# A change to a kernel

A Trainium2 kernel in raw Bass. Each change is traced through the code before it is run; then its result is given, and at the end why.

## The inputs

From the reference program:

~~~python
D_MODEL = 1024
BATCH = 1
SEQ = 512
DEPTH = 2
CTX_LEN = 256
GRID_W = 64
HEAD_DIM = 64
A_HEADS = 6
A_KV_HEADS = 2
B_HEADS = 6
B_KV_HEADS = 2
C_GROUPS = 4
C_GROUP_DIM = 64
A_Q = A_HEADS * HEAD_DIM
A_KV = A_KV_HEADS * HEAD_DIM
B_Q = B_HEADS * HEAD_DIM
B_KV = B_KV_HEADS * HEAD_DIM
C_WIDTH = C_GROUPS * C_GROUP_DIM
MIX_WIDTH = A_Q + B_Q + C_WIDTH
D_IN = A_Q + 2 * A_KV + B_Q + 2 * B_KV + C_WIDTH
WINDOW = 128
BLOCK = 128
D_FF = 2816
ROPE_THETA = 10000.0
NORM_EPS = 1e-6
N_MOD = 9
NEG_INF = -1e30
kernel_name = "hybrid_window_axial_fourier_macaron_dit"
_drawn_inputs = setup_inputs
def setup_inputs(seed: int = 0) -> dict:
    key = jax.random.key(seed)
    ks = jax.random.split(key, 24)
    f32 = jnp.float32
    nrm = lambda k, shape, s: jax.random.normal(k, shape, f32) * s
    gain = lambda k, shape: 1.0 + 0.02 * jax.random.normal(k, shape, f32)
    D, L = DEPTH, D_MODEL
    return {
        'x': nrm(ks[0], (BATCH, SEQ, D_MODEL), 1.0),
        'c': nrm(ks[1], (BATCH, D_MODEL), 1.0),
        'ctx': nrm(ks[2], (BATCH, CTX_LEN, D_MODEL), 1.0),
        'c_ctx': nrm(ks[3], (D_MODEL,), 1.0),
        'w_ada': nrm(ks[4], (D, L, N_MOD * L), 0.5 * L ** -0.5),
        'b_ada': nrm(ks[5], (D, N_MOD * L), 0.01),
        'g_ffn1': gain(ks[6], (D, L)),
        'g_mix': gain(ks[7], (D, L)),
        'g_ffn2': gain(ks[8], (D, L)),
        'w_in': nrm(ks[9], (D, L, D_IN), L ** -0.5),
        'g_qn': gain(ks[10], (D, HEAD_DIM)),
        'g_kn': gain(ks[11], (D, HEAD_DIM)),
        'sink': nrm(ks[12], (D, A_HEADS), 0.5),
        'w_four': nrm(ks[13], (D, C_GROUPS, C_GROUP_DIM, C_GROUP_DIM), C_GROUP_DIM ** -0.5),
        'w_out': nrm(ks[14], (D, MIX_WIDTH, L), MIX_WIDTH ** -0.5),
        'w1_gate': nrm(ks[15], (D, L, D_FF), L ** -0.5),
        'w1_up': nrm(ks[16], (D, L, D_FF), L ** -0.5),
        'w1_down': nrm(ks[17], (D, D_FF, L), D_FF ** -0.5),
        'w2_gate': nrm(ks[18], (D, L, D_FF), L ** -0.5),
        'w2_up': nrm(ks[19], (D, L, D_FF), L ** -0.5),
        'w2_down': nrm(ks[20], (D, D_FF, L), D_FF ** -0.5),
        'g_final': gain(ks[21], (L,)),
    }
def setup_inputs(seed=0):
    import zlib
    import numpy as np
    out = dict(_drawn_inputs(seed))
    spreads = {}
    factors = {'ctx': 2.857,
     'b_ada': 5.073,
     'g_ffn1': 8.0,
     'g_mix': 8.0,
     'g_ffn2': 8.0,
     'g_qn': 8.0,
     'g_kn': 8.0,
     'sink': 8.0,
     'g_final': 2.748}
    for name, (base, spread) in spreads.items():
        noise = np.random.default_rng([zlib.crc32(name.encode()), seed]).standard_normal(out[name].shape)
        drawn = base * np.exp(spread * noise) if base else spread * noise
        out[name] = __import__('jax').numpy.asarray(drawn.astype(out[name].dtype))
    for name, factor in factors.items():
        out[name] = (out[name] * factor).astype(out[name].dtype)
    return out
~~~

## The kernel

This version passes the check below. Parts that the changes do not touch are left out, as marked.

~~~python
from contextlib import ExitStack
import numpy as np
import concourse.bass as bass
from concourse import mybir
F32 = mybir.dt.float32
F32R = mybir.dt.float32r
BF16 = mybir.dt.bfloat16
ALU = mybir.AluOpType
ACT = mybir.ActivationFunctionType
AX = mybir.AxisListType
P = 128
D_MODEL, SEQ, CTX, DEPTH, D_FF = 1024, 512, 256, 2, 2816
GRID_W, HD, N_MOD = 64, 64, 9
NORM_EPS, NEG_INF, ROPE_THETA = 1e-6, -1e30, 10000.0
TOK = SEQ + CTX
KD = D_MODEL // P
NF = D_FF // P
GROUPS = 2
GF = NF // GROUPS
W_IN_TILES, W_OUT_TILES = 12, 8
FFN_TILES = 2 * NF + GROUPS * KD
SCALE = float(HD) ** -0.5
ADA_COLS = 384
ADA_UNITS = N_MOD * D_MODEL // ADA_COLS
UNITS_PER_STAGE = ADA_UNITS // 3
FIRST_UNITS = 6
UC = ADA_COLS // P
MODC = N_MOD * KD
KB, QB, KA, QA, VA, VB, UF = 0, (1, 2, 3), 4, (5, 6, 7), 8, 9, (10, 11)
ROPED = 8
P_RING, LAG = 4, 3
def w_in_width(layer, j):
    return TOK if layer < DEPTH - 1 or j in (VA, VB, KA, KB) else SEQ
def spans(width):
    return [(0, SEQ), (SEQ, TOK)] if width == TOK else [(0, SEQ)]
class Plan:
    def __init__(self):
# ... lines 38 to 41 left out
        for layer in range(DEPTH):
# ... lines 43 to 77 left out
def score_tiles(layer):
    blocks = 6 if layer < DEPTH - 1 else 4
    return [(b, kv, q, g) for b in range(2) for kv in range(2) for q in range(blocks) for g in range(3)]
def key_blocks(branch, q):
    if q >= 4:
        return []
    return list(range(max(0, q - 1), min(3, q + 1) + 1)) if branch == 0 else [0, 1, 2, 3]
def build(nc, x_t, ctx_t, c_cols, w_ada, b_ada, gains, g_final, qk_gain, sink, w_in, w_four, w_out,
# ... lines 86 to 89 left out
    with ctx:
        sem_of = {}
        def sem(name):
            sem_of[name] = ctx.enter_context(nc.semaphore(name))
            return sem_of[name]
        at = [nc.sbuf_base + 31 & ~31]
        def sb(name, shape, dt=F32, offset=None):
            size = int(np.prod(shape[1:])) * (2 if dt == BF16 else 4)
            if offset is None:
                offset = at[0]
                at[0] += size + 31 & ~31
            return nc.alloc_sbuf_tensor_at(name, shape, dt, offset=offset)
# ... lines 102 to 107 left out
        ones = sb("ones", [P, P])
        head_ones = sb("head_ones", [P, P])
        ident = sb("ident", [P, P])
# ... lines 111 to 125 left out
        vec_gate = sb("vec_gate", [P, 2, KD])
        row_max = sb("row_max", [P, 2])
        neg_max = sb("neg_max", [P, 4])
        row_sum = sb("row_sum", [P, 4])
        sink_exp = sb("sink_exp", [P, 4])
        row_tot = sb("row_tot", [P, 2])
        row_inv = sb("row_inv", [P, 4])
        acc = sb("acc", [P, TOK])
        rstd = sb("rstd", [P, TOK])
        work = at[0]
        room = nc.sbuf_usable_end - work
        ah = sb("ah", [P, GF, TOK], F32R, work)
        al = sb("al", [P, GF, TOK], F32R, work + 33792)
# ... lines 139 to 148 left out
        v2 = sb("v2", [P, 2, 6, 2 * P], F32R, work)
# ... lines 150 to 157 left out
        pos_lat = sb("pos_lat", [P, 2, 4, SEQ], F32, work + 55296)
        pos_ctx = sb("pos_ctx", [P, 2, 2, CTX], F32, work + 71680)
        v1 = sb("v1", [P, 6, 2, 2 * P], F32, work + 75776)
        four = sb("four", [P, 2, 2 * P], F32, work + 88064)
        wf = sb("wf", [P, 2, P], F32, work + 90112)
        k2 = sb("k2", [P, 2, 2, TOK], F32R, work + 12288)
        q2 = sb("q2", [P, 2, 3, TOK], F32R, work + 24576)
        prob = sb("prob", [P, P_RING, TOK], F32, work + 43008)
        pth = sb("pth", [P, 2, 6, 3 * P], F32R, work + 55296)
        ptl = sb("ptl", [P, 2, 6, 3 * P], F32R, work + 73728)
        corr = acc[:].rearrange("p (s n) -> p s n", s=2)
        osum = rstd[:].rearrange("p (s n) -> p s n", s=2)
        scratch = nc.dram_tensor("qk_parts", [8, 2, P, TOK], F32).ap()
        ring = [ctx.enter_context(nc.psum_tensor(f"ring{i}", [P, 1024], F32)) for i in range(2)]
        side = ctx.enter_context(nc.psum_tensor("side", [P, 1024], F32))
        bank = [ctx.enter_context(nc.psum_tensor(f"bank{i}", [P, 512], F32)) for i in range(2)]
# ... lines 174 to 183 left out
        ada_row_mm, ada_row_read, first_turned = sem("ada_row_mm"), sem("ada_row_read"), sem("first_turned")
        gate_ready = sem("gate_ready")
        silu_done, prod_done, ahi_done, alo_done = sem("silu_done"), sem("prod_done"), sem("ahi_done"), sem("alo_done")
        resid_done, sq_done, acc_done, ssq_ready = sem("resid_done"), sem("sq_done"), sem("acc_done"), sem("ssq_ready")
        std_done, rstd_ready, vec_ready = sem("std_done"), sem("rstd_ready"), sem("vec_ready")
        t1_ready, mod_done, x_ready = sem("t1_ready"), sem("mod_done"), sem("x_ready")
        tab_loaded, wf_zeroed, wf_loaded = sem("tab_loaded"), sem("wf_zeroed"), sem("wf_loaded")
        evac_done, four_mm, four_ready = sem("evac_done"), sem("four_mm"), sem("four_ready")
        v_turned, vhi_done, v_ready = sem("v_turned"), sem("vhi_done"), sem("v_ready")
        f1_done, v1_even, v1_odd = sem("f1_done"), sem("v1_even"), sem("v1_odd")
        f2_done = sem("f2_done")
        bn_done, bstd_done, brstd_done, unorm_done = sem("bn_done"), sem("bstd_done"), sem("brstd_done"), sem("unorm_done")
        sqh_done, rot_done, rope_done, qhi_done, qlo_done = sem("sqh_done"), sem("rot_done"), sem("rope_done"), sem("qhi_done"), sem("qlo_done")
        stored = [sem("stored_even"), sem("stored_odd")]
        stack_loaded = [sem("stack_loaded_even"), sem("stack_loaded_odd")]
        sc_done, max_done, nm_ready, exp_done = sem("sc_done"), sem("max_done"), sem("nm_ready"), sem("exp_done")
        tot_done, inv_ready, pn_ready = sem("tot_done"), sem("inv_ready"), sem("pn_ready")
        sink_exp_done = sem("sink_exp_done")
        p_turned, pth_done, pt_ready, pv_done = sem("p_turned"), sem("pth_done"), sem("pt_ready"), sem("pv_done")
        corr_done, osum_done, ohi_done, mix_ready = sem("corr_done"), sem("osum_done"), sem("ohi_done"), sem("mix_ready")
        fhi_done = sem("fhi_done")
        out_ready, out_stored = sem("out_ready"), sem("out_stored")
        CONSTS = 11
        def slot_free(eng, r, i=None, first=0):
            if r < 2:
                return
            name, value = plan.release[r - 2]
            if i is None:
                eng.wait_ge(sem_of[name], value)
            else:
                step = plan.release[r][1] - value
                assert plan.release[r][0] == name
                eng.wait_ge(sem_of[name], (i - first) * step + value)
        def tile_sizes(s):
            return ([KD] * (W_IN_TILES + W_OUT_TILES) if s["kind"] == "mix"
                    else ([KD] * 2 * GF + [GF] * KD) * GROUPS)
        NK = [nk for s in stages for nk in tile_sizes(s)]
        N_TILES = len(NK)
        def mix_counts(layer):
            before = sum(2 + len(score_tiles(l)) // 3 for l in range(layer))
            per = len(score_tiles(layer)) // 6
            return before + 2, before + 2 + per, before + 2 + 2 * per
        block = ctx.enter_context(nc.Block())
        @block.sync
        def _(sp):
            sp.dma_start(cond[:], c_cols).then_inc(const_loaded, 16)
            sp.dma_start(bias_ada[:], b_ada).then_inc(const_loaded, 16)
            for u in range(FIRST_UNITS):
                if u >= 4:
                    sp.wait_ge(ada_row_mm, u - 3)
                sp.dma_start(ada_first[u % 4][:], w_ada[u]).then_inc(ada_first_loaded[u % 4], 16)
                if u == 3:
                    sp.dma_start(h[:, :, 0:SEQ], x_t).then_inc(h_loaded, 16)
                    sp.dma_start(h[:, :, SEQ:TOK], ctx_t).then_inc(h_loaded, 16)
                    for dst, src in ((gain, gains), (gain_final, g_final), (qkg, qk_gain), (sinks, sink),
                                     (chan, dft_chan)):
                        sp.dma_start(dst[:], src).then_inc(more_loaded, 16)
            def load_w(t, slot, src, nk):
                if not isinstance(t, int) or t >= 2:
                    sp.wait_ge(wlo_ready, t - 1)
                sp.dma_start(raw[:, slot, 0:nk * P], src).then_inc(w_loaded[slot], 16)
            def load_ada(u):
                if not isinstance(u, int) or u > 0:
                    sp.wait_ge(ada_lat_done, u * KD)
                    sp.wait_ge(ada_prod_done, u * KD)
                sp.dma_start(ada_buf[:], w_ada[u + FIRST_UNITS]).then_inc(ada_loaded, 16)
            for s in stages:
                layer, n = s["layer"], s["n"]
                if s["kind"] == "mix":
                    load_w(s["t"], 0, w_in[layer, 0], KD)
                    load_w(s["t"] + 1, 1, w_in[layer, 1], KD)
                    sp.wait_ge(x_ready, KD * (n + 1))
                    sp.dma_start(rope_tab[:], rope).then_inc(tab_loaded, 16)
                    sp.dma_start(pos_lat[:], dft_lat).then_inc(tab_loaded, 16)
                    sp.dma_start(pos_ctx[:], dft_ctx).then_inc(tab_loaded, 16)
                    sp.wait_ge(wf_zeroed, layer + 1)
                    for g in range(4):
                        a = HD * (g % 2)
                        sp.dma_start(wf[a:a + HD, g // 2, a:a + HD], w_four[layer, g]).then_inc(wf_loaded, 16)
                    def store(q):
                        width = w_in_width(layer, q)
                        sp.wait_ge(qlo_done, 8 * layer + q + 1)
                        sp.dma_start(scratch[q, 0, :, 0:width], qkh[:, q % 2, 0:width].bitcast(F32)).then_inc(stored[q % 2], 16)
                        sp.dma_start(scratch[q, 1, :, 0:width], qkl[:, q % 2, 0:width].bitcast(F32)).then_inc(stored[q % 2], 16)
                    def load_stack(z):
# ... lines 269 to 274 left out
                        if z >= 2:
                            sp.wait_ge(sc_done, s["scores"] + len(s["tiles"]) // 4 * (z - 1))
                        rows = slice(kv * HD, kv * HD + HD)
                        for half in range(2):
                            part = slice(half * HD, half * HD + HD)
                            sp.dma_start(k2[part, slot, :, :].bitcast(F32),
                                         scratch[KA if branch == 0 else KB, :, rows, :].rearrange("x p c -> p x c")).then_inc(stack_loaded[slot], 16)
                            sp.dma_start(q2[part, slot, :, 0:width].bitcast(F32),
                                         scratch[chunks, half, rows, 0:width].rearrange("g p c -> p g c")).then_inc(stack_loaded[slot], 16)
                    for j in range(2, W_IN_TILES):
                        load_w(s["t"] + j, j % 2, w_in[layer, j], KD)
                        if 5 <= j:
                            store(j - 5)
                    load_w(s["t"] + 12, 0, w_out[layer, 0], KD)
                    store(7)
                    load_stack(0)
                    load_stack(1)
                    load_w(s["t"] + 13, 1, w_out[layer, 1], KD)
# ... lines 293 to 328 left out
        def _(pool):
# ... lines 330 to 347 left out
            def ada_ctx(u):
                for k in range(1, KD):
                    pool.wait_ge(ada_prod_done, u * KD + k + 1)
                    if k == 1:
                        if not isinstance(u, int) or u > 0:
                            pool.wait_ge(ada_turned, u)
                        pool.tensor_tensor(ada_acc[:, 1], ada_tmp[:, 0], ada_tmp[:, 1], ALU.add).then_inc(ada_ctx_done, 2)
                    else:
                        pool.wait_ge(ada_ctx_done, u * KD + k)
                        pool.tensor_tensor(ada_acc[:, 1], ada_acc[:, 1], ada_tmp[:, k % 2], ALU.add).then_inc(ada_ctx_done, 1)
            def sum_squares(n, width):
                for d in range(KD - 1):
                    pool.wait_ge(sq_done, KD * n + d + 1)
                    if d == 0:
                        if n > 0:
                            pool.wait_ge(ssq_ready, n)
                        pool.tensor_copy(acc[:, 0:width], sq[:, 0, 0:width]).then_inc(acc_done, 1)
                    else:
                        pool.wait_ge(acc_done, (KD - 1) * n + d)
                        pool.tensor_tensor(acc[:, 0:width], acc[:, 0:width], sq[:, d % 2, 0:width], ALU.add).then_inc(acc_done, 1)
            sum_squares(0, TOK)
            for s in stages:
                layer, n, ow = s["layer"], s["n"], s["out_width"]
                if s["kind"] == "mix":
                    pool.wait_ge(x_ready, KD * (n + 1))
                    pool.memset(wf[:], 0.0).then_inc(wf_zeroed, 1)
                    pool.wait_ge(tab_loaded, 48 * (layer + 1))
                    for q in range(8):
                        g, sl, width = 8 * layer + q, q % 2, w_in_width(layer, q)
                        pool.wait_ge(rot_done, g + 1)
                        if q >= 2:
                            pool.wait_ge(qlo_done, g - 1)
                        if width == TOK:
                            pool.tensor_copy(roped[:, sl, SEQ:TOK], un[:, sl, SEQ:TOK])
                        pool.tensor_tensor(rot[:, sl], rot[:, sl], rope_tab[:, 1], ALU.mult).then_inc(rope_done, 1)
                        pool.wait_ge(rope_done, 2 * g + 1)
                        pool.tensor_tensor(roped[:, sl, 0:SEQ], rot[:, sl], ucos[:, sl], ALU.add).then_inc(rope_done, 1)
                    for i, (b, kv, q, g) in enumerate(s["tiles"]):
                        si = s["scores"] + i
                        lo = SEQ - P * len(key_blocks(b, q))
                        pool.wait_ge(inv_ready, si + 1)
                        pool.tensor_scalar(prob[:, i % P_RING, lo:TOK], prob[:, i % P_RING, lo:TOK], row_inv[:, i % 4:i % 4 + 1], None,
                                           ALU.mult).then_inc(pn_ready, 1)
                    sum_squares(n + 1, ow)
                    continue
                for g in range(GROUPS):
                    u0, nu = plan.ada.get((n, g), (0, 0))
                    if nu:
                        if u0 == 0:
# ... lines 397 to 400 left out
        def act_w_in(act, s, split_hi):
# ... lines 402 to 404 left out
            def round_qk(q):
                width = w_in_width(layer, q)
                act.wait_ge(rope_done, 2 * (q0 + q) + 2)
                if q0 + q >= 2:
                    act.wait_ge(stored[q % 2], 32 * ((q0 + q) // 2))
                act.activation(qkh[:, q % 2, 0:width], roped[:, q % 2, 0:width], ACT.Copy).then_inc(qhi_done, 1)
            def head_std(j):
                width = w_in_width(layer, j)
                act.wait_ge(bn_done, 4 * layer + j - KB + 1)
                if 4 * layer + j - KB >= 1:
                    act.wait_ge(unorm_done, 4 * layer + j - KB)
                act.activation(rstd[:, 0:width], side[:, 0:width], ACT.Sqrt, bias=eps[:], scale=1.0 / HD).then_inc(bstd_done, 1)
            def round_values(b):
                for half, (a, n_) in enumerate(((0, 4), (4, 2))):
                    act.wait_ge(v_turned, 4 * layer + 2 * b + half + 1)
                    for kv, col in ((0, 0), (1, 3 * HD)):
                        last = act.activation(v2[:, b, a:a + n_, col:col + HD],
                                              bank[half][:, 0:n_ * P].rearrange("p (n f) -> p n f", f=P)[:, :, kv * HD:kv * HD + HD], ACT.Copy)
                    last.then_inc(vhi_done, 1)
# ... lines 424 to 452 left out
        def act_fourier(act, layer):
            for blk in (0, 2, 4):
                act.wait_ge(f1_done, 6 * layer + blk + 1)
                act.activation(v1[:, blk].rearrange("p c n -> p (c n)"), bank[0][:, 0:4 * P], ACT.Copy).then_inc(v1_even, 1)
            for c in range(2):
                wd = w_in_width(layer, UF[0])
                act.wait_ge(f2_done, 2 * layer + c + 1)
                act.activation(xh[:, 6 + c, 0:wd], side[:, 0:wd], ACT.Copy).then_inc(fhi_done, 1)
        @block.scalar
        def _(act):
            def split_hi(t, slot, nk):
                if isinstance(t, int):
                    act.wait_ge(w_loaded[slot], 16 * (t // 2 + 1))
                else:
                    act.wait_ge(w_loaded[slot], (t + (2 - slot)) * 8)
                if not isinstance(t, int) or t >= 2:
                    act.wait_ge(mm_done, t - 1)
                act.activation(whi[:, slot, 0:nk * P], raw[:, slot, 0:nk * P], ACT.Copy).then_inc(whi_ready, 1)
            def ada_products(u, ks):
                if ks[0] == 0:
                    act.wait_ge(ada_loaded, (u + 1) * 16)
                for k in ks:
                    if not isinstance(u, int) or u * KD + k >= 2:
                        act.wait_ge(ada_ctx_done, u * KD + (k - 1))
                    act.activation(ada_tmp[:, k % 2], ada_buf[:, k], ACT.Copy, scale=scond[:, 1, k:k + 1]).then_inc(ada_prod_done, 1)
            def square(n, d, width):
                if d >= 2:
                    act.wait_ge(acc_done, (KD - 1) * n + d - 1)
                act.activation(sq[:, d % 2, 0:width], h[:, d, 0:width], ACT.Square).then_inc(sq_done, 1)
# ... lines 482 to 514 left out
            for s in stages:
                layer, n, width, ow = s["layer"], s["n"], s["width"], s["out_width"]
                t = s["t"]
                if s["kind"] == "mix":
                    act_w_in(act, s, split_hi)
                    tiles = s["tiles"]
                    for i in range(len(tiles) + LAG + 6):
                        if i == 2:
                            act_fourier(act, layer)
                        if i < len(tiles):
# ... lines 525 to 532 left out
                            act.activation(prob[:, i % P_RING, lo:TOK], ring[(s["r"] + W_IN_TILES + i) % 2][:, lo:TOK], ACT.Exp,
                                           bias=neg_max[:, i % 4:i % 4 + 1], scale=SCALE,
                                           accum_out=row_sum[:, i % 4:i % 4 + 1]).then_inc(exp_done, 1)
                            if b == 0:
                                sc = 6 * layer + 3 * kv + g
# ... lines 538 to 540 left out
                        if 0 <= j < len(tiles):
                            b, kv, q, g = tiles[j]
                            sj, tr = s["scores"] + j, (s["scores"] + j) // 3
                            nb = len(key_blocks(b, q)) + 2
                            act.wait_ge(p_turned, sj + 1)
                            if g == 0 and j // 3 >= 2:
                                act.wait_ge(pv_done, tr - 1)
                            act.activation(pth[:, j // 3 % 2, 0:nb, g * P:(g + 1) * P],
                                           side[:, 0:nb * P].rearrange("p (n q) -> p n q", q=P), ACT.Copy).then_inc(pth_done, 1)
                        k = i - LAG - 4
                        if k >= 0 and k % 3 == 0 and k // 3 < len(tiles) // 3:
                            b, kv, q, g = tiles[k]
                            tr = s["scores"] // 3 + k // 3
                            here, there = slice(kv * HD, kv * HD + HD), slice((1 - kv) * HD, (1 - kv) * HD + HD)
                            act.wait_ge(pv_done, tr + 1)
                            act.activation(corr[here, k // 3 % 2], bank[k // 3 % 2][there, 0:3 * P], ACT.Copy).then_inc(corr_done, 1)
                        k = i - LAG - 5
                        if k >= 0 and k % 3 == 0 and k // 3 < len(tiles) // 3:
                            b, kv, q, g = tiles[k]
                            tr = s["scores"] // 3 + k // 3
                            here = slice(kv * HD, kv * HD + HD)
                            act.wait_ge(osum_done, tr + 1)
                            act.activation(xh[here, 3 * b:3 * b + 3, q * P:(q + 1) * P],
                                           osum[here, k // 3 % 2].rearrange("p (g q) -> p g q", q=P), ACT.Copy).then_inc(ohi_done, 1)
                    act.preload_act_table(ACT.Sqrt)
                    for d in range(W_OUT_TILES):
# ... lines 567 to 572 left out
                for g in range(GROUPS):
                    p0 = s["pairs"] + g * GF
                    def pair(tt, f, pi, nk_next, split=True, u=None):
                        if split:
                            split_hi(tt + 1, 1, KD)
# ... lines 578 to 620 left out
        def dve_w_in(dve, s, split_lo):
            layer, t = s["layer"], s["t"]
            e0, q0 = W_IN_TILES * layer, 8 * layer
            def head_norm_rope(j):
                sl, width = j % 2, w_in_width(layer, j)
                if j < KA:
                    b = 4 * layer + j - KB
                    dve.wait_ge(bstd_done, b + 1)
                    dve.reciprocal(rstd[:, 0:width], rstd[:, 0:width]).then_inc(brstd_done, 1)
                    dve.wait_ge(brstd_done, b + 1)
                    kq = 2 * layer + (1 if j == KB else 0)
                    dve.scalar_tensor_tensor(out=un[:, sl, 0:width], in0=un[:, sl, 0:width], scalar=qkg[:, kq:kq + 1],
                                             in1=rstd[:, 0:width], op0=ALU.mult, op1=ALU.mult).then_inc(unorm_done, 1)
                    dve.wait_ge(unorm_done, b + 1)
                dve.wait_ge(evac_done, e0 + j + 1)
                if j == 0:
                    dve.wait_ge(tab_loaded, 48 * (layer + 1))
                dve.stream_shuffle(rot[:, sl], un[:, sl, 0:SEQ], [i ^ 16 for i in range(32)])
                dve.tensor_tensor(ucos[:, sl], un[:, sl, 0:SEQ], rope_tab[:, 0], ALU.mult).then_inc(rot_done, 1)
            def rest_qk(q):
                width = w_in_width(layer, q)
                dve.wait_ge(qhi_done, q0 + q + 1)
                dve.tensor_tensor(qkl[:, q % 2, 0:width], roped[:, q % 2, 0:width], qkh[:, q % 2, 0:width].bitcast(F32),
                                  ALU.subtract).then_inc(qlo_done, 1)
            def rest_values(b):
                for half, (a, n_) in enumerate(((0, 4), (4, 2))):
                    dve.wait_ge(vhi_done, 4 * layer + 2 * b + half + 1)
                    for kv, hi, lo in ((0, 0, HD), (1, 3 * HD, 2 * HD)):
                        last = dve.tensor_tensor(
                            v2[:, b, a:a + n_, lo:lo + HD],
                            bank[half][:, 0:n_ * P].rearrange("p (n f) -> p n f", f=P)[:, :, kv * HD:kv * HD + HD],
                            v2[:, b, a:a + n_, hi:hi + HD].bitcast(F32), ALU.subtract)
                    last.then_inc(v_ready, 1)
# ... lines 654 to 663 left out
        def dve_fourier(dve, layer):
            for blk in (1, 3, 5):
                dve.wait_ge(f1_done, 6 * layer + blk + 1)
                dve.tensor_copy(v1[:, blk].rearrange("p c n -> p (c n)"), bank[1][:, 0:4 * P]).then_inc(v1_odd, 1)
            for c in range(2):
                wd = w_in_width(layer, UF[0])
                dve.wait_ge(fhi_done, 2 * layer + c + 1)
                dve.tensor_tensor(xl[:, 6 + c, 0:wd], side[:, 0:wd], xh[:, 6 + c, 0:wd].bitcast(F32), ALU.subtract).then_inc(mix_ready, 1)
        def dve_attention(dve, s):
            layer, tiles = s["layer"], s["tiles"]
            sinks_before = len(tiles) // 2 and sum(len(score_tiles(l)) // 2 for l in range(layer))
            for i in range(len(tiles) + LAG + 6):
                if i == 2:
                    dve_fourier(dve, layer)
                if i < len(tiles):
# ... lines 679 to 681 left out
                    dve.wait_ge(sc_done, si + 1)
                    dve.reduce_max(row_max[:, i % 2:i % 2 + 1], ring[(s["r"] + W_IN_TILES + i) % 2][:, lo:TOK], AX.X).then_inc(max_done, 1)
                    dve.wait_ge(max_done, si + 1)
                    m, nm = row_max[:, i % 2:i % 2 + 1], neg_max[:, i % 4:i % 4 + 1]
                    if b == 0:
                        if i == 0:
                            dve.wait_ge(sink_ready, 1)
                        sc = 6 * layer + 3 * kv + g
                        dve.tensor_scalar(nm, m, sinks8[:, sc:sc + 1], -SCALE, ALU.max, ALU.mult).then_inc(nm_ready, 1)
                    else:
                        dve.tensor_scalar(nm, m, -SCALE, None, ALU.mult).then_inc(nm_ready, 1)
                j = i - 1
                if 0 <= j < len(tiles):
                    b, kv, q, g = tiles[j]
                    sj = s["scores"] + j
                    tot = row_sum[:, j % 4:j % 4 + 1]
                    dve.wait_ge(exp_done, sj + 1)
                    if b == 0:
                        dve.wait_ge(sink_exp_done, sinks_before + j + 1)
                        dve.tensor_tensor(row_tot[:, j % 2:j % 2 + 1], tot, sink_exp[:, j % 4:j % 4 + 1], ALU.add).then_inc(tot_done, 1)
                        dve.wait_ge(tot_done, sinks_before + j + 1)
                        tot = row_tot[:, j % 2:j % 2 + 1]
                    dve.reciprocal(row_inv[:, j % 4:j % 4 + 1], tot).then_inc(inv_ready, 1)
                j = i - LAG
                if 0 <= j < len(tiles):
                    b, kv, q, g = tiles[j]
                    sj = s["scores"] + j
                    nb = len(key_blocks(b, q)) + 2
                    dve.wait_ge(pth_done, sj + 1)
                    part = slice(g * P, (g + 1) * P)
                    dve.tensor_tensor(ptl[:, j // 3 % 2, 0:nb, part], side[:, 0:nb * P].rearrange("p (n q) -> p n q", q=P),
                                      pth[:, j // 3 % 2, 0:nb, part].bitcast(F32), ALU.subtract).then_inc(pt_ready, 1)
                k = i - LAG - 4
                if k >= 0 and k % 3 == 0 and k // 3 < len(tiles) // 3:
                    b, kv, q, g = tiles[k]
                    tr = s["scores"] // 3 + k // 3
                    here = slice(kv * HD, kv * HD + HD)
                    dve.wait_ge(corr_done, tr + 1)
                    dve.tensor_tensor(osum[here, k // 3 % 2], bank[k // 3 % 2][here, 0:3 * P], corr[here, k // 3 % 2],
                                      ALU.add).then_inc(osum_done, 1)
                k = i - LAG - 5
                if k >= 0 and k % 3 == 0 and k // 3 < len(tiles) // 3:
                    b, kv, q, g = tiles[k]
                    tr = s["scores"] // 3 + k // 3
                    here, cols = slice(kv * HD, kv * HD + HD), slice(q * P, (q + 1) * P)
                    dve.wait_ge(ohi_done, tr + 1)
                    dve.tensor_tensor(xl[here, 3 * b:3 * b + 3, cols], osum[here, k // 3 % 2].rearrange("p (g q) -> p g q", q=P),
                                      xh[here, 3 * b:3 * b + 3, cols].bitcast(F32), ALU.subtract).then_inc(mix_ready, 1)
        @block.vector
        def _(dve):
            def split_lo(t, slot, nk):
                dve.wait_ge(whi_ready, t + 1)
                dve.tensor_tensor(wlo[:, slot, 0:nk * P], raw[:, slot, 0:nk * P], whi[:, slot, 0:nk * P].bitcast(F32),
                                  ALU.subtract).then_inc(wlo_ready, 1)
            def ada_lat(u, ks):
                for k in ks:
                    if k == 0:
                        dve.wait_ge(ada_loaded, (u + 1) * 16)
                        if not isinstance(u, int) or u > 0:
                            dve.wait_ge(ada_turned, u)
                        dve.tensor_scalar(ada_acc[:, 0], ada_buf[:, 0], scond[:, 0, 0:1], None, ALU.mult).then_inc(ada_lat_done, 1)
                    else:
                        dve.wait_ge(ada_lat_done, u * KD + k)
                        dve.scalar_tensor_tensor(out=ada_acc[:, 0], in0=ada_buf[:, k], scalar=scond[:, 0, k:k + 1],
                                                 in1=ada_acc[:, 0], op0=ALU.mult, op1=ALU.add).then_inc(ada_lat_done, 1)
            def ada_reduce(u):
                dve.wait_ge(ada_turned, u + 1)
                for c in range(2):
                    dve.tensor_reduce(ada_sum[:, c], bank[c][:, 0:ADA_COLS].rearrange("p (n k) -> p n k", k=P), AX.X,
                                      ALU.add).then_inc(ada_red_done, 1)
                dve.wait_ge(ada_red_done, u * 4 + 4)
                for c in range(2):
                    cols = bass.ds((u + FIRST_UNITS) * UC, UC)
                    dve.tensor_tensor(modv[:, c, cols], ada_sum[:, c], bias_ada[:, cols], ALU.add).then_inc(ada_red_done, 1)
            def gates(n, layer, stage, units, gate_scale):
                dve.wait_ge(ada_red_done, 2 + 4 * (units - FIRST_UNITS))
                if n > 0:
                    dve.wait_ge(resid_done, stages[n]["resid"])
                col = MODC * layer + 3 * KD * stage
                for c in range(2):
                    dve.tensor_scalar(vec_gate[:, c], modv[:, c, col + 2 * KD:col + 3 * KD], gate_scale, None,
                                      ALU.mult).then_inc(gate_ready, 1)
                dve.wait_ge(gate_ready, 2 * (n + 1))
# ... lines 765 to 799 left out
            def residual(t_done, d, slot, width):
                dve.wait_ge(mm_done, t_done)
                for c, (a, b) in enumerate(spans(width)):
                    last = dve.scalar_tensor_tensor(out=h[:, d, a:b], in0=ring[slot][:, a:b], scalar=vec_gate[:, c, d:d + 1],
                                                    in1=h[:, d, a:b], op0=ALU.mult, op1=ALU.add)
                last.then_inc(resid_done, 1)
# ... lines 806 to 868 left out
        def pe_mixer(pe, s, product, product_pair):
            layer, n, t, r, tiles = s["layer"], s["n"], s["t"], s["r"], s["tiles"]
# ... lines 871 to 873 left out
            def head_squares(j):
                b, width = 4 * layer + j - KB, w_in_width(layer, j)
                pe.wait_ge(evac_done, e0 + j + 1)
                if j > KB:
                    pe.wait_ge(bstd_done, b)
                for a, c in spans(width):
                    last = pe.matmul(side[:, a:c], head_ones[:], acc[:, a:c], start=True, stop=True)
                last.then_inc(bn_done, 1)
            def turn_values(b):
                pe.wait_ge(evac_done, e0 + VA + b + 1)
                for half, (a, n_) in enumerate(((0, 4), (4, 2))):
                    if b == 1:
                        pe.wait_ge(v_ready, 4 * layer + half + 1)
                    elif half == 0:
                        pe.wait_ge(four_ready, layer + 1)
                    for m in range(n_):
                        last = pe.transpose(bank[half][:, m * P:(m + 1) * P], un[:, b, (a + m) * P:(a + m + 1) * P], ident[:])
                    last.then_inc(v_turned, 1)
            def fourier():
                for blk in range(6):
# ... lines 894 to 900 left out
                    for c in range(2):
                        last = pe.matmul(bank[blk % 2][:, c * 2 * P:(c + 1) * 2 * P], uf[:, c, src * P:(src + 1) * P], four[:, c],
                                         start=True, stop=True)
                    last.then_inc(f1_done, 1)
                pe.wait_ge(v1_even, 3 * layer + 3)
                pe.wait_ge(v1_odd, 3 * layer + 3)
                pe.wait_ge(tab_loaded, 48 * (layer + 1))
                for c in range(2):
                    if c == 1:
                        pe.wait_ge(mix_ready, mix_counts(layer)[0] - 1)
                    for tab, b0, nb, (lo, hi) in ((pos_lat, 0, 4, (0, SEQ)), (pos_ctx, 4, 2, (SEQ, TOK)))[:2 if blocks == 6 else 1]:
                        for m in range(nb):
                            for part in range(2):
# ... lines 914 to 964 left out
                last.then_inc(sc_done, 1)
            def turn_probs(i):
                b, kv, q, g = tiles[i]
                si = s["scores"] + i
                nb = len(key_blocks(b, q)) + 2
                lo = TOK - nb * P
                pe.wait_ge(pn_ready, si + 1)
                if i >= 1:
                    pe.wait_ge(pt_ready, si)
                else:
                    pe.wait_ge(mix_ready, mix_counts(layer)[0])
                for m in range(nb):
                    last = pe.transpose(side[:, m * P:(m + 1) * P], prob[:, i % P_RING, lo + m * P:lo + (m + 1) * P], ident[:])
                last.then_inc(p_turned, 1)
            def weigh_values(k):
                b, kv, q, g = tiles[3 * k]
                tr = s["scores"] // 3 + k
                keys = key_blocks(b, q) + [4, 5]
                pe.wait_ge(pt_ready, s["scores"] + 3 * k + 3)
                pe.wait_ge(v_ready, 4 * (layer + 1))
                if k >= 2:
                    pe.wait_ge(osum_done, tr - 1)
                for m, kb in enumerate(keys):
                    for pt in (pth, ptl):
                        last = pe.matmul(bank[k % 2][:, 0:3 * P], v2[:, b, kb, kv * P:(kv + 1) * P], pt[:, k % 2, m, :],
                                         start=(m == 0 and pt is pth), stop=(m == len(keys) - 1 and pt is ptl))
                last.then_inc(pv_done, 1)
            for i in range(len(tiles) + LAG + 4):
                if i == 2:
                    fourier()
                if i < len(tiles):
# ... lines 996 to 1003 left out
            for d in range(W_OUT_TILES):
                slot_free(pe, r + d)
                pe.wait_ge(wlo_ready, t + d + 1)
                product(ring[(r + d) % 2], d % 2, KD, xh, xl, s["out_width"], order=[6, 7, 0, 1, 2, 3, 4, 5],
                        k_wait=(lambda k: pe.wait_ge(mix_ready, ready[k]) if k in ready else None) if d == 0 else None)
        @block.tensor
        def _(pe):
            def product(out, slot, nk, xs_hi, xs_lo, width, done=None, k_wait=None, order=None):
                order = order or list(range(nk))
                for i, k in enumerate(order):
                    if k_wait:
                        k_wait(k)
                    w_h, w_l = whi[:, slot, k * P:(k + 1) * P], wlo[:, slot, k * P:(k + 1) * P]
                    for m, (w, x) in enumerate(((w_h, xs_hi), (w_h, xs_lo), (w_l, xs_hi))):
                        for a, b in spans(width):
                            last = pe.matmul(out[:, a:b], w, x[:, k, a:b], start=(i == 0 and m == 0),
                                             stop=(i == nk - 1 and m == 2))
                last.then_inc(mm_done, 1)
# ... lines 1022 to 1034 left out
            def sum_chunks(n, width):
                pe.wait_ge(acc_done, (KD - 1) * (n + 1))
                for a, b in spans(width):
                    pe.matmul(side[:, a:b], ones[:], acc[:, a:b], start=True, stop=False)
                pe.wait_ge(sq_done, KD * (n + 1))
                for a, b in spans(width):
                    last = pe.matmul(side[:, a:b], ones[:], sq[:, (KD - 1) % 2, a:b], start=False, stop=True)
                last.then_inc(ssq_ready, 1)
            def ada_turn(u):
                pe.wait_ge(ada_lat_done, (u + 1) * KD)
                pe.wait_ge(ada_ctx_done, (u + 1) * KD)
                pe.wait_ge(ada_red_done, u * 4 + 2)
                for c in range(2):
                    for m in range(UC):
                        last = pe.transpose(bank[c][:, m * P:(m + 1) * P], ada_acc[:, c, m * P:(m + 1) * P], ident[:])
                last.then_inc(ada_turned, 1)
            pe.wait_ge(cond_ready, 1)
            pe.wait_ge(consts_ready, CONSTS)
            def turn_first(u):
                pe.wait_ge(ada_row_read, u + 1)
                for m in range(UC):
                    o = 2 * (UC * u + m)
                    last = pe.transpose(ring[1][:, o:o + 2], ada_rows[:, u % 2, m * P:(m + 1) * P], ident[0:2, 0:2])
                last.then_inc(first_turned, 1)
# ... lines 1059 to 1077 left out
                def one(tt, slot):
                    pe.wait_ge(wlo_ready, tt + 1)
                    product(ring[slot], slot, KD, xh, xl, width)
# ... lines 1081 to 1107 left out
                    def down(tt, slot):
                        pe.wait_ge(wlo_ready, tt + 1)
                        product(ring[slot], slot, GF, ah, al, width,
                                k_wait=lambda k: pe.wait_ge(alo_done, a0 + max(k + 1, GF - 2)) if k == 0 or k >= GF - 2 else None)
# ... lines 1112 to 1121 left out
def columns_of_w_in():
    a_q, a_k, a_v, b_q, b_k, b_v, u = 0, 384, 512, 640, 1024, 1152, 1280
    head = lambda base, i: list(range(base + i * HD, base + (i + 1) * HD))
    run = lambda base: list(range(base, base + P))
    pairs = lambda base: [head(base, g) + head(base, g + 3) for g in range(3)]
    tiles = [run(b_k)] + pairs(b_q) + [run(a_k)] + pairs(a_q) + [run(a_v), run(b_v), run(u), run(u + P)]
    return [i for tile in tiles for i in tile]
def rows_of_w_out():
    head = lambda base, i: list(range(base + i * HD, base + (i + 1) * HD))
    rows = [i for base in (0, 384) for g in range(3) for i in head(base, g) + head(base, g + 3)]
    return rows + list(range(768, 1024))
# ... lines 1133 to 1141 left out
    def dft(n):
        k = np.outer(np.arange(n), np.arange(n)) % n
        return np.cos(2 * np.pi * k / n) / np.sqrt(n), np.sin(2 * np.pi * k / n) / np.sqrt(n)
# ... lines 1145 to 1149 left out
    def positions(n):
        cos, sin = dft(n)
        return np.stack([cos, -sin]).reshape(2, n // P, P, n).transpose(2, 0, 1, 3)
    f = lambda a: np.ascontiguousarray(a, dtype=np.float32)
    return f(rope), f(chan), f(positions(SEQ)), f(positions(CTX))
def kernel(**inputs):
# ... lines 1156 to 1164 left out
    arrays = {
# ... lines 1166 to 1172 left out
        "qk_gain": c(np.tile(np.stack([a["g_qn"], a["g_kn"]], 1).reshape(DEPTH * 2, HD), (1, 2)).T),
        "sink": c(np.broadcast_to(a["sink"].reshape(1, -1), (P, DEPTH * 6))),
        "w_in": tiles(a["w_in"][:, :, columns_of_w_in()], W_IN_TILES),
# ... lines 1176 to 1182 left out
    args = {k: nc.dram_tensor(k, v.shape, mybir.dt.from_np(v.dtype), kind="ExternalInput").ap() for k, v in arrays.items()}
    out = nc.dram_tensor("out", (P, KD, SEQ), F32, kind="ExternalOutput").ap()
# ... lines 1185 to 1188 left out
~~~

## The check

Each version is built for the chip and then run in the instruction-level simulator with its race detector on. The run must end, and the outputs must be finite and agree with the reference within bounds. A version can fail by a data race, a semaphore race, a deadlock, NaN or inf, wrong values, a read of memory that it has not written, or a refusal by the build. The simulator fills memory that was never written with NaN and refuses most reads of bytes that still belong to an earlier tile.

## Change 1, to the kernel above

~~~diff
--- before.py
+++ after.py
@@ -28,7 +28,7 @@
 MODC = N_MOD * KD
 KB, QB, KA, QA, VA, VB, UF = 0, (1, 2, 3), 4, (5, 6, 7), 8, 9, (10, 11)
 ROPED = 8
-P_RING, LAG = 4, 3
+P_RING, LAG = 3, 2
 def w_in_width(layer, j):
     return TOK if layer < DEPTH - 1 or j in (VA, VB, KA, KB) else SEQ
 def spans(width):
@@ -129,7 +129,7 @@
         row_sum = sb("row_sum", [P, 4])
         sink_exp = sb("sink_exp", [P, 4])
         row_tot = sb("row_tot", [P, 2])
-        row_inv = sb("row_inv", [P, 4])
+        row_inv = sb("row_inv", [P, 8])
         acc = sb("acc", [P, TOK])
         rstd = sb("rstd", [P, TOK])
         work = at[0]
@@ -163,6 +163,7 @@
         k2 = sb("k2", [P, 2, 2, TOK], F32R, work + 12288)
         q2 = sb("q2", [P, 2, 3, TOK], F32R, work + 24576)
         prob = sb("prob", [P, P_RING, TOK], F32, work + 43008)
+        diag = sb("diag", [P, 2, 3, P], F32, work + 52224)
         pth = sb("pth", [P, 2, 6, 3 * P], F32R, work + 55296)
         ptl = sb("ptl", [P, 2, 6, 3 * P], F32R, work + 73728)
         corr = acc[:].rearrange("p (s n) -> p s n", s=2)
@@ -187,6 +188,7 @@
         resid_done, sq_done, acc_done, ssq_ready = sem("resid_done"), sem("sq_done"), sem("acc_done"), sem("ssq_ready")
         std_done, rstd_ready, vec_ready = sem("std_done"), sem("rstd_ready"), sem("vec_ready")
         t1_ready, mod_done, x_ready = sem("t1_ready"), sem("mod_done"), sem("x_ready")
+        pos_loaded = sem("pos_loaded")
         tab_loaded, wf_zeroed, wf_loaded = sem("tab_loaded"), sem("wf_zeroed"), sem("wf_loaded")
         evac_done, four_mm, four_ready = sem("evac_done"), sem("four_mm"), sem("four_ready")
         v_turned, vhi_done, v_ready = sem("v_turned"), sem("vhi_done"), sem("v_ready")
@@ -197,9 +199,10 @@
         stored = [sem("stored_even"), sem("stored_odd")]
         stack_loaded = [sem("stack_loaded_even"), sem("stack_loaded_odd")]
         sc_done, max_done, nm_ready, exp_done = sem("sc_done"), sem("max_done"), sem("nm_ready"), sem("exp_done")
-        tot_done, inv_ready, pn_ready = sem("tot_done"), sem("inv_ready"), sem("pn_ready")
+        tot_done, inv_ready, diag_done = sem("tot_done"), sem("inv_ready"), sem("diag_done")
         sink_exp_done = sem("sink_exp_done")
         p_turned, pth_done, pt_ready, pv_done = sem("p_turned"), sem("pth_done"), sem("pt_ready"), sem("pv_done")
+        oadd_done = sem("oadd_done")
         corr_done, osum_done, ohi_done, mix_ready = sem("corr_done"), sem("osum_done"), sem("ohi_done"), sem("mix_ready")
         fhi_done = sem("fhi_done")
         out_ready, out_stored = sem("out_ready"), sem("out_stored")
@@ -232,7 +235,7 @@
                 if u >= 4:
                     sp.wait_ge(ada_row_mm, u - 3)
                 sp.dma_start(ada_first[u % 4][:], w_ada[u]).then_inc(ada_first_loaded[u % 4], 16)
-                if u == 3:
+                if u == 0:
                     sp.dma_start(h[:, :, 0:SEQ], x_t).then_inc(h_loaded, 16)
                     sp.dma_start(h[:, :, SEQ:TOK], ctx_t).then_inc(h_loaded, 16)
                     for dst, src in ((gain, gains), (gain_final, g_final), (qkg, qk_gain), (sinks, sink),
@@ -252,10 +255,10 @@
                 if s["kind"] == "mix":
                     load_w(s["t"], 0, w_in[layer, 0], KD)
                     load_w(s["t"] + 1, 1, w_in[layer, 1], KD)
+                    load_w(s["t"] + 2, 0, w_in[layer, 2], KD)
+                    load_w(s["t"] + 3, 1, w_in[layer, 3], KD)
                     sp.wait_ge(x_ready, KD * (n + 1))
                     sp.dma_start(rope_tab[:], rope).then_inc(tab_loaded, 16)
-                    sp.dma_start(pos_lat[:], dft_lat).then_inc(tab_loaded, 16)
-                    sp.dma_start(pos_ctx[:], dft_ctx).then_inc(tab_loaded, 16)
                     sp.wait_ge(wf_zeroed, layer + 1)
                     for g in range(4):
                         a = HD * (g % 2)
@@ -281,8 +284,11 @@
                                          scratch[KA if branch == 0 else KB, :, rows, :].rearrange("x p c -> p x c")).then_inc(stack_loaded[slot], 16)
                             sp.dma_start(q2[part, slot, :, 0:width].bitcast(F32),
                                          scratch[chunks, half, rows, 0:width].rearrange("g p c -> p g c")).then_inc(stack_loaded[slot], 16)
-                    for j in range(2, W_IN_TILES):
+                    for j in range(4, W_IN_TILES):
                         load_w(s["t"] + j, j % 2, w_in[layer, j], KD)
+                        if j == 6:
+                            sp.dma_start(pos_lat[:], dft_lat).then_inc(pos_loaded, 16)
+                            sp.dma_start(pos_ctx[:], dft_ctx).then_inc(pos_loaded, 16)
                         if 5 <= j:
                             store(j - 5)
                     load_w(s["t"] + 12, 0, w_out[layer, 0], KD)
@@ -371,7 +377,7 @@
                 if s["kind"] == "mix":
                     pool.wait_ge(x_ready, KD * (n + 1))
                     pool.memset(wf[:], 0.0).then_inc(wf_zeroed, 1)
-                    pool.wait_ge(tab_loaded, 48 * (layer + 1))
+                    pool.wait_ge(tab_loaded, 16 * (layer + 1))
                     for q in range(8):
                         g, sl, width = 8 * layer + q, q % 2, w_in_width(layer, q)
                         pool.wait_ge(rot_done, g + 1)
@@ -384,10 +390,13 @@
                         pool.tensor_tensor(roped[:, sl, 0:SEQ], rot[:, sl], ucos[:, sl], ALU.add).then_inc(rope_done, 1)
                     for i, (b, kv, q, g) in enumerate(s["tiles"]):
                         si = s["scores"] + i
-                        lo = SEQ - P * len(key_blocks(b, q))
+                        if i == 0:
+                            pool.wait_ge(f1_done, 6 * (layer + 1))
+                        if g == 0 and i >= 6:
+                            pool.wait_ge(pv_done, si // 3 - 1)
                         pool.wait_ge(inv_ready, si + 1)
-                        pool.tensor_scalar(prob[:, i % P_RING, lo:TOK], prob[:, i % P_RING, lo:TOK], row_inv[:, i % 4:i % 4 + 1], None,
-                                           ALU.mult).then_inc(pn_ready, 1)
+                        pool.tensor_scalar(diag[:, i // 3 % 2, g], ident[:], row_inv[:, i % 8:i % 8 + 1], None,
+                                           ALU.mult).then_inc(diag_done, 1)
                     sum_squares(n + 1, ow)
                     continue
                 for g in range(GROUPS):
@@ -553,7 +562,7 @@
                             tr = s["scores"] // 3 + k // 3
                             here, there = slice(kv * HD, kv * HD + HD), slice((1 - kv) * HD, (1 - kv) * HD + HD)
                             act.wait_ge(pv_done, tr + 1)
-                            act.activation(corr[here, k // 3 % 2], bank[k // 3 % 2][there, 0:3 * P], ACT.Copy).then_inc(corr_done, 1)
+                            act.activation(corr[here, k // 3 % 2], bank[0][there, 0:3 * P], ACT.Copy).then_inc(corr_done, 1)
                         k = i - LAG - 5
                         if k >= 0 and k % 3 == 0 and k // 3 < len(tiles) // 3:
                             b, kv, q, g = tiles[k]
@@ -634,7 +643,7 @@
                     dve.wait_ge(unorm_done, b + 1)
                 dve.wait_ge(evac_done, e0 + j + 1)
                 if j == 0:
-                    dve.wait_ge(tab_loaded, 48 * (layer + 1))
+                    dve.wait_ge(tab_loaded, 16 * (layer + 1))
                 dve.stream_shuffle(rot[:, sl], un[:, sl, 0:SEQ], [i ^ 16 for i in range(32)])
                 dve.tensor_tensor(ucos[:, sl], un[:, sl, 0:SEQ], rope_tab[:, 0], ALU.mult).then_inc(rot_done, 1)
             def rest_qk(q):
@@ -701,7 +710,9 @@
                         dve.tensor_tensor(row_tot[:, j % 2:j % 2 + 1], tot, sink_exp[:, j % 4:j % 4 + 1], ALU.add).then_inc(tot_done, 1)
                         dve.wait_ge(tot_done, sinks_before + j + 1)
                         tot = row_tot[:, j % 2:j % 2 + 1]
-                    dve.reciprocal(row_inv[:, j % 4:j % 4 + 1], tot).then_inc(inv_ready, 1)
+                    if j >= 8:
+                        dve.wait_ge(diag_done, sj - 7)
+                    dve.reciprocal(row_inv[:, j % 8:j % 8 + 1], tot).then_inc(inv_ready, 1)
                 j = i - LAG
                 if 0 <= j < len(tiles):
                     b, kv, q, g = tiles[j]
@@ -717,8 +728,10 @@
                     tr = s["scores"] // 3 + k // 3
                     here = slice(kv * HD, kv * HD + HD)
                     dve.wait_ge(corr_done, tr + 1)
-                    dve.tensor_tensor(osum[here, k // 3 % 2], bank[k // 3 % 2][here, 0:3 * P], corr[here, k // 3 % 2],
-                                      ALU.add).then_inc(osum_done, 1)
+                    o = osum[here, k // 3 % 2]
+                    dve.tensor_tensor(o, bank[0][here, 0:3 * P], corr[here, k // 3 % 2], ALU.add).then_inc(oadd_done, 1)
+                    dve.wait_ge(oadd_done, tr + 1)
+                    dve.tensor_tensor(o, o, bank[1][here, 0:3 * P], ALU.mult).then_inc(osum_done, 1)
                 k = i - LAG - 5
                 if k >= 0 and k % 3 == 0 and k // 3 < len(tiles) // 3:
                     b, kv, q, g = tiles[k]
@@ -904,7 +917,7 @@
                     last.then_inc(f1_done, 1)
                 pe.wait_ge(v1_even, 3 * layer + 3)
                 pe.wait_ge(v1_odd, 3 * layer + 3)
-                pe.wait_ge(tab_loaded, 48 * (layer + 1))
+                pe.wait_ge(pos_loaded, 32 * (layer + 1))
                 for c in range(2):
                     if c == 1:
                         pe.wait_ge(mix_ready, mix_counts(layer)[0] - 1)
@@ -968,7 +981,7 @@
                 si = s["scores"] + i
                 nb = len(key_blocks(b, q)) + 2
                 lo = TOK - nb * P
-                pe.wait_ge(pn_ready, si + 1)
+                pe.wait_ge(exp_done, si + 1)
                 if i >= 1:
                     pe.wait_ge(pt_ready, si)
                 else:
@@ -982,11 +995,13 @@
                 keys = key_blocks(b, q) + [4, 5]
                 pe.wait_ge(pt_ready, s["scores"] + 3 * k + 3)
                 pe.wait_ge(v_ready, 4 * (layer + 1))
-                if k >= 2:
-                    pe.wait_ge(osum_done, tr - 1)
+                pe.wait_ge(diag_done, s["scores"] + 3 * k + 3)
+                if k >= 1:
+                    pe.wait_ge(osum_done, tr)
+                pe.matmul(bank[1][:, 0:3 * P], ones[:], diag[:, k % 2].rearrange("p g q -> p (g q)"), start=True, stop=True)
                 for m, kb in enumerate(keys):
                     for pt in (pth, ptl):
-                        last = pe.matmul(bank[k % 2][:, 0:3 * P], v2[:, b, kb, kv * P:(kv + 1) * P], pt[:, k % 2, m, :],
+                        last = pe.matmul(bank[0][:, 0:3 * P], v2[:, b, kb, kv * P:(kv + 1) * P], pt[:, k % 2, m, :],
                                          start=(m == 0 and pt is pth), stop=(m == len(keys) - 1 and pt is ptl))
                 last.then_inc(pv_done, 1)
             for i in range(len(tiles) + LAG + 4):
~~~

### Trace

1. Hunks in order.
- `P_RING, LAG` go from 4, 3 to 3, 2: `prob` has 3 slots, bytes 43008 to 52224.
- `row_inv` widens to 8 columns.
- New `diag` [P,2,3,P] fp32 at work+52224, 3072 bytes, ending at 55296.
- New semaphores `pos_loaded`, `diag_done`, `oadd_done`; `pn_ready` is removed.
- The `h` and small-constant loads move from u==3 to u==0.
- Mix loads: `w_in` tiles 2 and 3 move ahead of the `x_ready` wait; `pos_lat`/`pos_ctx` move to j==6 on `pos_loaded`; the loop starts at j=4.
- `tab_loaded` waits go from 48 to 16 per layer (pool, dve).
- Pool writes `diag = ident * row_inv` in place of scaling `prob`.
- Act `corr` reads `bank[0]`.
- Dve guards `row_inv` reuse, then adds from `bank[0]` and multiplies by `bank[1]`.
- PE: `fourier` waits `pos_loaded`; `turn_probs` waits `exp_done`; `weigh_values` adds a `ones @ diag` matmul into `bank[1]`, values into `bank[0]`.

2. Counts on the load semaphores. One DMA per layer remains on `tab_loaded`: 16, 32, as waited. Two on `pos_loaded`: 32, 64, as waited. `store(j - 5)` still runs for j=5..11, then `store(7)`, so no store is lost. Early `load_w(t+2)` waits `wlo_ready >= t+1`; the split of tile t needs nothing that the sync queue issues later, as far as the printed lines go. The first-unit move changes no count.

3. Do the later `pos_lat`/`pos_ctx` loads (55296 to 75776) overwrite live bytes? They come after `x_ready` on the sync queue, later than before, so the earlier FFN users are finished. PE reads them behind `pos_loaded`. `pth` (same bytes) is first written after `p_turned`, which follows `mix_ready`. Closed by those waits.

4. `diag` bytes 52224 to 55296 were slot 3 of `prob`. Pool's first write waits `f1_done >= 6*(layer+1)` and `inv_ready`. Which w_in-phase buffers alias these bytes is in the left-out lines 139 to 157. Slot reuse: tile i=6, g=0 waits `pv_done >= si//3 - 1`; for layer 0 that is 1, meaning group 0's last matmul is done. The Trainium skill, "TensorE: Matmul & The Clock Gate", states that matmuls start and end in program order, so the earlier `diag` matmul is done too. PE reads slot k%2 after `diag_done >= scores+3k+3`. Both directions are ordered.

5. `row_inv`: for j=8, `diag_done >= sj-7` is 1, tile 0's read of column 0. Closed. Across layers `sum_squares` lies between.

6. Banks. `weigh_values(k)` waits `osum_done >= tr` for k>=1: group k-1's multiply, which follows `oadd_done`, which follows `corr_done`. Both banks are free. For k=0 the previous users are `act_fourier` (bank 0) and `dve_fourier` (bank 1); PE has waited `v1_even` and `v1_odd` inside `fourier()` at i==2. Dve's multiply reads `bank[1]` after `corr_done`, after `pv_done`. It has one PSUM input, and `o` and `bank[1][here]` start on the same partition. `ones @ diag` puts `row_inv[q]` in column g*P+q on all partitions, which is the right normaliser.

7. Cycle over the single bank? The PE loop body (lines 996 to 1003) is left out. Act does `corr` for group k at i=3k+LAG+4=3k+6, dve finishes `osum` at the same i. `weigh_values(k+1)` needs `pt_ready` for tile 3k+5 (dve i=3k+7), after that `osum`. No printed cycle there.

8. Neighbours of the moved `pt_ready` step at LAG=2, start of the loop. Act at i=2: `act_fourier` first, waiting `f1_done`, `f2_done`; then exp of tile 2; then j=0 waits `p_turned`. Dve at i=2: `dve_fourier`, then max of tile 2, reciprocal 1, `ptl` 0. PE at i=2: `fourier()`, scores 2, then turn 0, waiting `mix_ready`, which dve gives in `dve_fourier`. `fourier` now waits nothing from later steps. Pool's `f1_done` wait blocks only `diag`. This runs through.

9. The removed normalisation carried an ordering: what else depended on `pn_ready`? Chain before: `reciprocal` (reads `row_sum` or `row_tot`) → `inv_ready` → pool → `pn_ready` → `p_turned` → act's wait. Now `p_turned` for tile j follows `exp_done` j and `pt_ready >= sj` (`mix_ready` for the stage's first tile). Test `row_sum[:, i%4]`: exp i overwrites what dve read for tile i-4 at dve step i-3. Exp i needs `neg_max` i, produced at dve step i, through a wait on `nm_ready` that sits in the left-out lines 525 to 532. Dve program order puts the read earlier, but completion must be shown by a wait. For b==0 dve waits `tot_done` itself after the read. For b==1 the reader is the `reciprocal`, signalling `inv_ready`, on which only pool waits. Pool's `diag_done` for tile i-4 reaches PE only at `weigh_values`, then `pv_done` reaches act at step 3k+6.

10. Numbers for b==1, tile t=3k+g read, overwritten by exp t+4. For g=0: exp 3k+4 runs before act sees `pv_done` k at step 3k+6. The act wait `pv_done >= tr-1` concerns group two back. So the pool route does not cover it. The other route: act before exp t+4 has waited `p_turned` for tile t+1 (step t+3). Turn t+1 waited `pt_ready >= s(t+1)`, the `ptl` of tile t, dve step t+2, later in the dve queue than `reciprocal` t (step t+1). `nm_ready` t+4 is later still. The Trainium skill, "PSUM — Partial Sum Buffer", states that the VectorE queue is strict FIFO, and a later increment from the same in-order engine follows the earlier operand read in issue, though completion order is not stated there. Between them dve waits on itself (`max_done`) each step. The ordering rests on these waits for later dve increments; the explicit chain through `pn_ready` is gone.

11. Same-engine reuse on dve: `row_tot[:, j%2]` is written at tile j+2 after `reciprocal` j read it. Old chain: at LAG=3 dve waited `pth_done` j only at step j+3, the step that writes `row_tot` j+2 first, so the reuse never leaned on `pn_ready`. It is write-after-read on one engine, with dve's own wait on `max_done` between the two, unchanged by the diff.

12. `prob` ring of 3: exp i overwrites slot of tile i-3. Act waited `p_turned` for tile i-3 at step i-1 (j=i-LAG) before its `pth` copy. For i=3: step 2 waits turn 0. Closed by `act.wait_ge(p_turned, sj + 1)`. First `prob` write is unchanged in time.

13. Values: unnormalised probabilities lie in [0,1]; with the sink dominating they are small but the hi/lo split is relative. `row_tot` is at least 1, so `row_inv` is finite.

14. Weighing. No printed line gives a certain fault. The riskiest access is exp t+4 rewriting `row_sum` after the branch-1 `reciprocal`, closed through `pt_ready` and `p_turned` from a later dve instruction; next comes `diag` aliasing, guarded by `pool.wait_ge(f1_done, ...)`. A data race remains possible; a pass is the forecast.

Verdict before the run: it passes the check (chance of passing: 62 in 100).

### Result

The version passed the check.

## Why change 1 passed

A near version failed with a data race:

~~~text
PsumBankConflict: PSUM bank conflict (core 0): Activation READ(side) and the earlier PE WRITE(side) both use PSUM bank 5, partitions 0-31, and nothing orders them: the earlier instruction is PE instruction #4039 and engine Activation is only synchronized with PE instructions through #4036.
Prior Instruction I-9773 :  PE Matmult out=[dt.float32@side_set+896:[[1024, 128], [1, 128]]] in=[dt.float32@diag_113_set+256:[[768, 128], [1, 128]], dt.float32@ones_55_set:[[128, 128], [1, 128]]] start_tensor_calc=True stop_tensor_calc=True tile_size=(128, 128) tile_position=(0, 0) 
[cut]
~~~

From that version to this one (the hunks that bear on the fault; one other is left out):

~~~diff
--- before.py
+++ after.py
@@ -729,9 +729,8 @@
                     here = slice(kv * HD, kv * HD + HD)
                     dve.wait_ge(corr_done, tr + 1)
-                    o, at_g0 = osum[:, k // 3 % 2], bank[k // 3 % 2]
-                    dve.tensor_tensor(o[here], at_g0[here, 0:3 * P], corr[here, k // 3 % 2], ALU.add).then_inc(oadd_done, 1)
+                    o = osum[here, k // 3 % 2]
+                    dve.tensor_tensor(o, bank[0][here, 0:3 * P], corr[here, k // 3 % 2], ALU.add).then_inc(oadd_done, 1)
                     dve.wait_ge(oadd_done, tr + 1)
-                    dve.tensor_tensor(o[here, 0:P], o[here, 0:P], at_g0[here, 3 * P:4 * P], ALU.mult)
-                    dve.tensor_tensor(o[here, P:3 * P], o[here, P:3 * P], side[here, TOK:TOK + 2 * P], ALU.mult).then_inc(osum_done, 1)
+                    dve.tensor_tensor(o, o, bank[1][here, 0:3 * P], ALU.mult).then_inc(osum_done, 1)
                 k = i - LAG - 5
                 if k >= 0 and k % 3 == 0 and k // 3 < len(tiles) // 3:
@@ -997,14 +996,11 @@
                 pe.wait_ge(pt_ready, s["scores"] + 3 * k + 3)
                 pe.wait_ge(v_ready, 4 * (layer + 1))
-                if k >= 2:
-                    pe.wait_ge(osum_done, tr - 1)
                 pe.wait_ge(diag_done, s["scores"] + 3 * k + 3)
                 if k >= 1:
                     pe.wait_ge(osum_done, tr)
-                for g, o in enumerate((bank[k % 2][:, 3 * P:4 * P], side[:, TOK:TOK + P], side[:, TOK + P:TOK + 2 * P])):
-                    pe.matmul(o, ones[:], diag[:, k % 2, g], start=True, stop=True)
+                pe.matmul(bank[1][:, 0:3 * P], ones[:], diag[:, k % 2].rearrange("p g q -> p (g q)"), start=True, stop=True)
                 for m, kb in enumerate(keys):
                     for pt in (pth, ptl):
-                        last = pe.matmul(bank[k % 2][:, 0:3 * P], v2[:, b, kb, kv * P:(kv + 1) * P], pt[:, k % 2, m, :],
+                        last = pe.matmul(bank[0][:, 0:3 * P], v2[:, b, kb, kv * P:(kv + 1) * P], pt[:, k % 2, m, :],
                                          start=(m == 0 and pt is pth), stop=(m == len(keys) - 1 and pt is ptl))
                 last.then_inc(pv_done, 1)
~~~

The new access most likely to break is the PE write that broadcasts `row_inv`. It needs a PSUM bank that no other engine touches meanwhile. The Trainium skill, "PSUM — Partial Sum Buffer", gives the rule: two engines in one bank × quadrant collide even on disjoint columns. The message applies the same rule.

The near version wrote two of the three blocks to `side[:, TOK:TOK + P]` and `side[:, TOK + P:TOK + 2 * P]`. The message's output offset 896 is 768+128, and the `diag` offset 256 is g=2. A bank holds 512 fp32, so columns 512 to 1023 of `side` are one bank, bank 5 in the message. The Activation reader is likely the `pth` copy of `side[:, 0:nb * P]`, which enters that bank for nb of 5 or 6. It waits on `p_turned`, which covers the transposes, not the `diag` matmuls issued after them. The passing kernel has the same copy, but `weigh_values` there leaves `side` alone.

This version writes `bank[1][:, 0:3 * P]` and keeps the values in `bank[0]`. For k >= 1, `pe.wait_ge(osum_done, tr)` holds both writes until the previous group's multiply is done; that multiply follows `oadd_done` and `corr_done`. The reads follow `pv_done`, raised by a later matmul; matmuls end in program order, as step 4 notes. A chip run: not run.

The trace in hindsight. Step 6 decided it: it followed `osum_done`, `oadd_done`, `corr_done` and `pv_done` round both banks. Step 14 ranked `row_sum` reuse as the riskiest access, while the near run points at the bank of the `diag` matmul.

Steps 2 and 3 (earlier users of the bytes), 4 (aliases of `diag`), 7 and 8 (PE loop body, part of `fourier`) and 9 (the `nm_ready` wait) rested on left-out lines. Steps 10 and 12 took act's `j` as `i - LAG`, and the line that sets it is left out too. The result settles, for the checker only, that the `diag` bytes, the single-bank cycle and the `row_sum` reuse of step 10 raise no race or deadlock. It does not say which wait orders the `row_sum` reuse.

To carry over. When a change adds a matmul output in PSUM, work out its 512-column bank and list every other engine's access to that bank, spare columns of an existing tensor included. Each such access in a quadrant that the new matmul writes must be ordered with the new matmul in both directions, here by waits.
